# A change to a kernel

A Trainium2 kernel in raw Bass. Each change is traced through the code before it is run; then its result is given, and at the end why.

## The inputs

From the reference program:

~~~python
D_MODEL = 1024
BATCH = 1
SEQ = 2048
DEPTH = 1
DEC_BATCH = 8
DEC_SEQ = 16
PAST_LEN = 1024
CHUNK = 64
Q_BLOCK = 128
FOX_DIM = 64
FOX_HEADS = (D_MODEL // 2) // FOX_DIM
FOX_WIDTH = FOX_HEADS * FOX_DIM
GDN_DK = 128
GDN_DV = 128
GDN_HEADS = (D_MODEL // 2) // GDN_DV
GDN_QK = GDN_HEADS * GDN_DK
GDN_WIDTH = GDN_HEADS * GDN_DV
GDN_CONV_CH = 2 * GDN_QK + GDN_WIDTH
GDN_CONV = 4
MIX_WIDTH = FOX_WIDTH + GDN_WIDTH
D_FF = ((8 * D_MODEL // 3 + 127) // 128) * 128
FFN_CONV = 3
N_IN = 3 * FOX_WIDTH + FOX_HEADS + GDN_CONV_CH + 2 * GDN_HEADS + GDN_WIDTH
EPS = 1e-6
kernel_name = 'hybrid_fox_gdn_convffn_stream_step'
~~~

The reference program's inputs, by name, type and shape:

~~~text
x_prompt: float32 [1, 2048, 1024]
x_sample: float32 [8, 16, 1024]
cache_fox_k: float32 [1, 8, 1024, 8, 64]
cache_fox_v: float32 [1, 8, 1024, 8, 64]
cache_fox_logf: float32 [1, 8, 1024, 8]
state_gdn: float32 [1, 8, 4, 128, 128]
state_gdn_conv: float32 [1, 8, 3, 1536]
state_ffn_conv: float32 [1, 8, 2, 5632]
w_in: float32 [1, 1024, 3600]
b_fox_f: float32 [1, 8]
gdn_conv_w: float32 [1, 4, 1536]
gdn_a_log: float32 [1, 4]
gdn_dt_bias: float32 [1, 4]
gdn_norm_w: float32 [1, 128]
w_o: float32 [1, 1024, 1024]
norm_mix_w: float32 [1, 1024]
norm_ffn_w: float32 [1, 1024]
w_up: float32 [1, 1024, 5632]
ffn_conv_w: float32 [1, 3, 5632]
ffn_conv_b: float32 [1, 5632]
w_down: float32 [1, 2816, 1024]
norm_final_w: float32 [1024]
~~~

## The kernel

This version passes the check below. Parts that the changes do not touch are left out, as marked.

~~~python
from contextlib import ExitStack
import concourse.bass as bass
from concourse import mybir
P = 128
NEG = -1e30
EPS = 1e-6
F32 = mybir.dt.float32
F32R = mybir.dt.float32r
ALU = mybir.AluOpType
ACT = mybir.ActivationFunctionType
AX = mybir.AxisListType
BANK = 512
class Phase:
    def __init__(self, nc, name):
        self.nc, self.name, self.sems, self.stack = nc, name, [], ExitStack()
    def sb(self, name, shape, dt=F32):
        return self.stack.enter_context(self.nc.sbuf_tensor(f"{self.name}_{name}", shape, dt))
    def sem(self, name):
        s = self.nc.alloc_semaphore(f"{self.name}_{name}")
        self.sems.append(s)
        return s
# ... lines 22 to 27 left out
        self.eng, self.sem, self.n = eng, sem, 0
# ... lines 29 to 34 left out
def build_constants(nc, c, first_loads):
    ph = Phase(nc, "const")
    pool_done, sums_done, step_sem = ph.sem("pool_done"), ph.sem("sums_done"), ph.sem("pool_step")
    DB, DS = c["DB"], c["DS"]
# ... lines 39 to 102 left out
def project(nc, c, io, bank):
    ph = Phase(nc, "proj")
    D, FW, FH, GC, GH, GW, CW = (c[k] for k in ("D", "FW", "FH", "GC", "GH", "GW", "CW"))
    DB, DS, SEQ = c["DB"], c["DS"], c["SEQ"]
    KD, NCH, H3 = D // P, GC // P, CW - 1
    GT = 4
    W = GT * P
    NG = SEQ // W
# ... lines 111 to 124 left out
    rows = ph.sb("rows", [P, 4, BANK])
# ... lines 126 to 180 left out
    with nc.Block() as block:
# ... lines 182 to 188 left out
        def _(pe):
            def turn(g, m):
                T, at, s, _ = place(g, m)
                pe.wait_ge(xn_ready, T + 1)
                for h in range(2):
                    pe.wait_ge(xnT_ready, 2 * T + (h + 1))
                    for k in range(HB):
                        mm = pe.transpose(bank[:, h, k * P:(k + 1) * P],
                                          xn[:, s, (h * HB + k) * P:(h * HB + k + 1) * P], c["ident"][:])
                    mm.then_inc(xn_turned, 1)
# ... lines 199 to 254 left out
        def _(act):
# ... lines 256 to 266 left out
            def row_copies(g, m):
                T, _, _, _ = place(g, m)
# ... lines 269 to 279 left out
                nc.scalar.activation(gln[:, 0:tiles], gexp[:, 0:tiles], ACT.Ln, bias=c["ones"][:, 0:1]) \
# ... lines 281 to 293 left out
            def silu(G, g, ch):
                s, width = ch % 2, P if g is None else W
# ... lines 296 to 298 left out
                cols = slice(SEQ, SEQ + P) if g is None else bass.ds(g * W, W)
# ... lines 300 to 351 left out
        def _(dve):
# ... lines 353 to 393 left out
            def conv(G, g, ch):
                s, n, st = ch % 2, NCH * G + ch, 5 * (NCH * G + ch)
                width = P if g is None else W
# ... lines 397 to 463 left out
def delta(nc, c, io, bank):
    ph = Phase(nc, "gdn")
    GH, GC, DK, DV, FW, DB, DS, SEQ = (c[k] for k in ("GH", "GC", "DK", "DV", "FW", "DB", "DS", "SEQ"))
# ... lines 467 to 469 left out
    def wide(name, n=GH):
# ... lines 471 to 481 left out
    nwT, dl, S, oc, osq, on, mixed = (wide(n) for n in ("nwT", "dl", "S", "oc", "osq", "on", "mixed"))
# ... lines 483 to 501 left out
    with nc.Block() as block:
        @block.sync
        def _(sp):
            def load(t, qkv_free, gb_free, z_free):
                rows = bass.ds(t * P, P)
# ... lines 507 to 537 left out
        def _(pe):
            def chunk(t, streams):
                tri, total, mask = (c["tri_s"], c["same_stream"], c["decay_mask_s"]) if streams else \
# ... lines 541 to 543 left out
                def turn(j):
                    for h in range(GH):
                        mm = pe.transpose(bank[:, j, h * P:(h + 1) * P], qkvT[:, j * GH + h, :], c["ident"][:])
                    mm.then_inc(s["tok_turned"], 1)
# ... lines 548 to 634 left out
            def finish_streams(t):
                pe.wait_ge(s["state_loaded"], 16)
                for out, sem, first, second, cols in ((6, "dlT_mm", vb, XT, nwT), (7, "oT_mm", dl, AT, qGT)):
# ... lines 638 to 650 left out
                    mm.then_inc(s[sem], 1)
# ... lines 652 to 667 left out
        def _(act):
            def chunk(t, streams):
# ... lines 670 to 687 left out
                for n, (dst, b) in enumerate(((knT, 5), (kbT, 6), (qnT, 7), (qGT, 1))):
                    act.wait_ge(s["unitT_mm"], 4 * t + (n + 1))
                    nc.scalar.copy(dst[:], heads(b)).then_inc(s["unitT_out"], 1)
                for n in range(2, levels):
                    for a in range(2):
                        act.wait_ge(s["xt_mm"], TR * t + (2 * (n - 2) + a + 1))
                        nc.scalar.copy(half(XT, a), bank_half(3 + a)).then_inc(s["xt_ready"], 1)
                act.wait_ge(s["wt_mm"], t + 1)
                nc.scalar.mul(nwT[:], heads(5), -1.0).then_inc(s["nwt_ready"], 1)
                if streams:
                    act.wait_ge(s["dlT_mm"], 1)
                    nc.scalar.copy(dlT[:], heads(6)).then_inc(s["dlT_ready"], 1)
                    act.wait_ge(s["oT_mm"], 1)
                    nc.scalar.copy(oT[:], heads(7)).then_inc(s["oT_ready"], 1)
                act.wait_ge(s["o_mm"], t + 1)
                act.wait_ge(s["o_scaled"], t + 1)
                nc.scalar.copy(oc[:], heads(0)).then_inc(s["o_out"], 1)
                act.wait_ge(s["o_out"], t + 2)
# ... lines 706 to 714 left out
            act.sem_inc(s["o_out"], 1)
# ... lines 716 to 721 left out
        def _(pool):
# ... lines 723 to 745 left out
                nc.gpsimd.tensor_tensor(XT[:], x0[:], spread(c["ident"][:].unsqueeze(1), [P, GH, P]), ALU.add) \
                    .then_inc(s["xt0_ready"], 1)
            pool.sem_inc(s["mix_stored"], 16)
            pool.sem_inc(s["o_scaled"], 1)
            pool.sem_inc(s["mix_ready"], 1)
# ... lines 751 to 762 left out
        def _(dve):
            def chunk(t, streams):
# ... lines 765 to 769 left out
                tt(gs[:, 2 * GH:], gs[:, GH:2 * GH], gs[:, 0:GH], ALU.subtract).then_inc(s["gsum_v"], 1)
                dve.wait_ge(s["decay_mm"], t + 1)
                tt(dx[:], heads(4), per_head(gs[:, 0:GH]), ALU.subtract).then_inc(s["decay_v"], 1)
# ... lines 773 to 776 left out
                nc.vector.tensor_scalar(f_q[:], unit[:, 0:GH], float(DK) ** -0.5, None, ALU.mult).then_inc(s["fac_v"], 1)
# ... lines 778 to 797 left out
                for a in range(2):
                    dve.wait_ge(s["x0_step"], 2 * t + (a + 1))
                    tt(half(X, a), half(wn, a), spread(c["ident"][:].unsqueeze(1), [P, HH, P]), ALU.add) \
                        .then_inc(s["x_ready"], 1)
                for n in range(1, levels):
# ... lines 803 to 806 left out
                    for a in range(2):
                        dve.wait_ge(s["y_mm"], YR * t + (2 * (n - 1) + a + 1))
                        t_, sem = (X, "x_ready") if n < levels - 1 else (XT, "xt_last")
                        tt(half(t_, a), bank_half(7 if a == 0 else 1), half(t_, a), ALU.add).then_inc(s[sem], 1)
# ... lines 811 to 829 left out
                        dve.wait_ge(s["sb_mm"], b + 1)
                        for h in range(GH):
                            nc.vector.scalar_tensor_tensor(S_s[:, b, h, :], S_s[:, b, h, :], ex_s[:, b, h:h + 1],
                                                           bank[:, 2 + b % 2, h * P:(h + 1) * P], ALU.mult, ALU.add) \
                                .then_inc(s["sb_ready"], 1)
                        if b + 2 < DB:
                            rows_of(b + 2)
            nc.vector.memset(S[:], 0.0).then_inc(s["state_ready"], GH)
            nc.vector.memset(so[:], 1.0).then_inc(s["o_sum"], 1)
            with dve.Fori(0, NC) as t:
                chunk(t, False)
            chunk(NC, True)
    ph.close()
def fox_prompt(nc, c, io, bank):
    ph = Phase(nc, "foxp")
# ... lines 845 to 1057 stand in the diff
    FH, FD, FW, DB, DS, PAST, SEQ = (c[k] for k in ("FH", "FD", "FW", "DB", "DS", "PAST", "SEQ"))
    NP = FW // P
    NK = PAST // P
    GB = 4
    NBK = (NK + GB - 1) // GB
    KW = [min(GB, NK - g * GB) for g in range(NBK)]
    ROWS = 2 * DS
    assert FW == NP * P and 2 * FD == P and NBK <= 2 and FH * DS == P
    k, v = ph.sb("k", [P, 2, NK, FW]), ph.sb("v", [P, 2, NK, FW])
    v_new = ph.sb("v_new", [DS, 2, FW])
    f = ph.sb("f", [P, 2, NK, FH])
    kT = ph.sb("kT", [P, NP, PAST])
    q_tok, k_tok, f_new = ph.sb("q_tok", [P, FW]), ph.sb("k_tok", [P, FW]), ph.sb("f_new", [P, FH])
    qT, kT_new = ph.sb("qT", [P, NP, P]), ph.sb("kT_new", [P, NP, P])
    q_heads = ph.sb("q_heads", [P, 2, NP, P])
    f_after = ph.sb("f_after", [P, NK, FH])
# ... lines 1074 to 1076 left out
    logits = ph.sb("logits", [P, PAST + DS])
    low = ph.sb("low", [P, NBK + 1])
    neg_max, row_sum, inv_sum = (ph.sb(n, [P, 1]) for n in ("nmax", "rsum", "inv"))
    pT, pT_new = ph.sb("pT", [P, NK, P]), ph.sb("pT_new", [DS, P])
    head_rows = ph.sb("head_rows", [DS, P])
    oT, o = ph.sb("oT", [P, NP, P]), ph.sb("o", [P, FW])
    s = {n: ph.sem(n) for n in (
        "new_loaded new_turned new_ready kf_loaded0 kf_loaded1 v_loaded0 v_loaded1 q_ready f_step f_ready kt_mm kt_out_v "
        "kt_out_a s_mm s_out max_ready p_ready inv_ready pn_ready pt_mm pt_out pv_mm o_out o_turned o_ready o_stored"
    ).split()}
    def each_stream(eng, body):
        with eng.Fori(0, DB // 2 - 1) as i:
# ... lines 1089 to 1094 left out
    with nc.Block() as block:
        @block.sync
        def _(sp):
            for dst, src in ((q_tok, io["q_tok"][SEQ:, :]), (k_tok, io["k_s"]), (f_new, io["logf_s"])):
                sp.dma_start(dst[:], src).then_inc(s["new_loaded"], 16)
# ... lines 1100 to 1102 left out
            with sp.Fori(0, DB // 2) as i:
                for a in range(2):
                    b = 2 * i + a
                    sp.wait_ge(s["s_mm"], b + 1)
                    one = bass.ds(b, 1)
                    sp.dma_start(k[:, a], ck[one].rearrange("o p n d -> (o p) n d")).then_inc(s[f"kf_loaded{a}"], 16)
                    sp.dma_start(f[:, a], cf[one].rearrange("o p n h -> (o p) n h")).then_inc(s[f"kf_loaded{a}"], 16)
                    sp.wait_ge(s["pv_mm"], b + 1)
                    sp.dma_start(v[:, a], cv[one].rearrange("o p n d -> (o p) n d")).then_inc(s[f"v_loaded{a}"], 16)
                    sp.dma_start(v_new[:, a], io["v_s"][bass.ds(b * DS, DS), :]).then_inc(s[f"v_loaded{a}"], 16)
            sp.wait_ge(s["o_ready"], 1)
            sp.dma_start(io["mix_tok"][SEQ:, 0:FW], o[:]).then_inc(s["o_stored"], 16)
            sp.wait_ge(s["o_stored"], 16)
        @block.tensor
        def _(pe):
            pe.sem_inc(s["s_mm"], 2)
            pe.sem_inc(s["pv_mm"], 2)
            pe.wait_ge(s["new_loaded"], 48)
            for n, src in enumerate((q_tok, k_tok)):
                for p in range(NP):
                    mm = pe.transpose(bank[:, n, p * P:(p + 1) * P], src[:, p * P:(p + 1) * P], c["ident"][:])
                mm.then_inc(s["new_turned"], 1)
            pe.wait_ge(s["new_ready"], 4)
            def turn_k(i, a):
# ... lines 1127 to 1129 left out
                for n in range(NK):
                    out = "kt_out_v" if n % 2 == 0 else "kt_out_a"
                    pe.wait_ge(s[out], (NK // 2) * b + (n // 2 + 1))
                    for p in range(NP):
                        mm = pe.transpose(bank[:, n % 4, p * P:(p + 1) * P], k[:, a, n, p * P:(p + 1) * P],
                                          c["ident"][:])
                    mm.then_inc(s["kt_mm"], 1)
            def body(i, a, last):
# ... lines 1138 to 1142 left out
                for g in range(NBK):
# ... lines 1144 to 1170 left out
                mm.then_inc(s["pt_mm"], 1)
                pe.wait_ge(s[f"v_loaded{a}"], 32 * i + 32)
                pe.wait_ge(s["pt_out"], 2 * b + 5)
                for p in range(NP):
                    at = bank[:, 7, p * ROWS:(p + 1) * ROWS]
                    rows = slice(p * ROWS, (p + 1) * ROWS)
# ... lines 1177 to 1179 left out
                mm.then_inc(s["pv_mm"], 1)
            turn_k(0, 0)
            each_stream(pe, body)
            pe.wait_ge(s["o_out"], 2 * DB)
# ... lines 1184 to 1187 left out
        def _(act):
            act.sem_inc(s["kt_out_a"], 2)
# ... lines 1190 to 1196 left out
            def body(i, a, last):
                b = 2 * i + a
                act.wait_ge(s["max_ready"], b + 1)
                nc.scalar.activation(logits[:], logits[:], ACT.Exp, scale=-1.0, bias=neg_max[:],
                                     accum_out=row_sum[:]).then_inc(s["p_ready"], 1)
# ... lines 1202 to 1206 left out
        def _(dve):
            tt, cp = nc.vector.tensor_tensor, nc.vector.tensor_copy
            dve.sem_inc(s["kt_out_v"], 2)
            dve.sem_inc(s["pt_out"], 3)
# ... lines 1211 to 1220 left out
            def parts(i, a):
                b = 2 * i + a
                dve.wait_ge(s["s_mm"], b + 1)
                for e in range(2):
                    rows = q_heads[e * FD:(e + 1) * FD, a]
                    dst = bass.AP(tensor=rows.tensor, offset=rows.offset + e * DS,
                                  ap=[list(rows.ap[0]), [P + 2 * DS, NP], [1, DS]])
                    cp(dst, qT[e * FD:(e + 1) * FD, :, bass.ds(b * DS, DS)]).then_inc(s["q_ready"], 1)
                dve.wait_ge(s[f"kf_loaded{a}"], 32 * i + 32)
                dve.wait_ge(s["f_ready"], 2 * b)
                nc.vector.memset(f_after[:, NK - 1, :], 0.0).then_inc(s["f_step"], 1)
                for n in range(NK - 2, -1, -1):
                    dve.wait_ge(s["f_step"], (NK + 1) * b + (NK - 1 - n))
                    tt(f_after[:, n, :], f_after[:, n + 1, :], f[:, a, n + 1, :], ALU.add).then_inc(s["f_step"], 1)
                tt(f_rows[:, a], spread(f_new[:].unsqueeze(2), [P, FH, DS]),
                   spread(c["before_q"][:, bass.ds(b, 1), :], [P, FH, DS]), ALU.mult).then_inc(s["f_step"], 1)
                cp(f_key[:, a], spread(f[:, a].unsqueeze(3), [P, NK, FH, DS])).then_inc(s["f_ready"], 1)
                dve.wait_ge(s["f_step"], (NK + 1) * b + (NK + 1))
# ... lines 1239 to 1247 left out
            def body(i, a, last):
# ... lines 1249 to 1253 left out
                for n, (bk, at, w) in enumerate(pieces):
                    nc.vector.tensor_scalar(logits[:, at:at + w], bank[:, bk, 0:w], -1.0, None, ALU.mult, ALU.min,
                                            accum_out=low[:, n:n + 1]).then_inc(s["s_out"], 1)
                dve.wait_ge(s["s_out"], (NBK + 1) * b + (NBK + 1))
                nc.vector.tensor_reduce(neg_max[:], low[:], AX.X, ALU.min).then_inc(s["max_ready"], 1)
                if not last:
                    copy_k(*following(i, a))
                dve.wait_ge(s["p_ready"], b + 1)
                nc.vector.reciprocal(inv_sum[:], row_sum[:]).then_inc(s["inv_ready"], 1)
                dve.wait_ge(s["inv_ready"], b + 1)
                nc.vector.tensor_scalar(logits[:], logits[:], inv_sum[:], None, ALU.mult) \
                    .then_inc(s["pn_ready"], 1)
                dve.wait_ge(s["pt_mm"], b + 1)
# ... lines 1267 to 1271 left out
                dve.wait_ge(s["pv_mm"], b + 3)
                for e in range(2):
                    src = bank[e * FD:(e + 1) * FD, 7, 0:NP * ROWS].rearrange("p (c t) -> p c t", t=ROWS)
# ... lines 1275 to 1282 left out
def mix(nc, c, io, bank):
    ph = Phase(nc, "mix")
    D, SEQ, NT = c["D"], c["SEQ"], c["NT"]
    M = c["FW"] + c["GW"]
    KD, KM, HB = D // P, M // P, BANK // P
    ND = D // BANK
# ... lines 1289 to 1301 left out
    def rows(t):
# ... lines 1303 to 1447 left out
def ffn_up(nc, c, io, bank):
    ph = Phase(nc, "up")
    D, F2, FC, DB, DS, SEQ = (c[k] for k in ("D", "F2", "FC", "DB", "DS", "SEQ"))
    KD, NF2, H2 = D // P, F2 // P, FC - 1
    NF, R = NF2 // 2, DB * H2 + H2
    RS = DB * H2
    chunks = [(n * BANK, BANK, False) for n in range(SEQ // BANK)] + [(SEQ, P, True)]
    NK, UNITS = len(chunks), 2 * len(chunks)
# ... lines 1456 to 1469 left out
        at = (4 * q + n) * P
# ... lines 1471 to 1492 left out
    with nc.Block() as block:
# ... lines 1494 to 1522 left out
        def _(pe):
# ... lines 1524 to 1534 left out
            def body(i, a, last):
                pe.wait_ge(s["w_split"], 2 * i + (a + 1))
                for n, (col, width, _), unit, _, _ in each_chunk(i, a):
                    cols = slice(col, col + width)
# ... lines 1539 to 1555 left out
        def _(act):
# ... lines 1557 to 1565 left out
            def body(i, a, last):
                for n, (col, width, streams), unit, slot, stores in each_chunk(i, a):
# ... lines 1568 to 1570 left out
                    for e in range(2):
                        act.wait_ge(s["up_mm"], unit + (e + 1 + UNITS))
                        act.wait_ge(s["conv_done"], unit + (e + 1))
                        src = bank[:, pair(n) + e, 0:width]
# ... lines 1575 to 1589 left out
            for part, at in row_parts:
                cols = slice(at, at + part.shape[1])
# ... lines 1592 to 1595 left out
        def _(dve):
# ... lines 1597 to 1613 left out
            def body(i, a, last):
                f = 2 * i + a
                for n, (col, width, streams), unit, slot, _ in each_chunk(i, a):
# ... lines 1617 to 1641 left out
                    nc.vector.tensor_tensor(acc[:, slot, 0, 0:width], acc[:, slot, 0, 0:width],
                                            acc[:, slot, 1, 0:width], ALU.mult).then_inc(s["g_ready"], 1)
# ... lines 1644 to 1647 left out
            for q in range(NF2 // 4):
                dve.wait_ge(s["tail_turned"], q + 1)
                cp(rows_of(q), bank[0:R, 6 + q % 2, :]).then_inc(s["tail_read"], 1)
# ... lines 1651 to 1657 left out
def ffn_down(nc, c, io, bank):
    ph = Phase(nc, "down")
    D, F2, SEQ = c["D"], c["F2"], c["SEQ"]
    NF, TB = F2 // 2 // P, BANK // P
    NB, ND, UT = SEQ // BANK, D // BANK, TB // 2
# ... lines 1663 to 1669 left out
    s = {n: ph.sem(n) for n in (
        "norm_loaded w0_loaded w1_loaded w_hi_ready w_split g0_loaded g1_loaded g_hi_ready g_split g_used down_mm "
        "r_ready squared ln_done rs_ready weighed yn_ready").split()}
    h_loaded, y_stored = ([ph.sem(f"{n}{j}") for j in range(TB)] for n in ("h_loaded", "y_stored"))
# ... lines 1674 to 1696 left out
    with nc.Block() as block:
        @block.sync
        def _(sp):
            def load_w(f, a):
                if not isinstance(f, int) or f >= 2:
                    sp.wait_ge(s["w_split"], f - 1)
                sp.dma_start(y[:, a], io["w_down"][0][bass.ds(f * P, P), :]).then_inc(s[f"w{a}_loaded"], 16)
# ... lines 1704 to 1755 left out
        def split_steps(eng, split_unit, split_w, drain):
            def body(at, following, first):
                def split(at, f, a):
                    if first:
                        split_w(f, a)
                    for q in range(at.units):
                        split_unit(at, f, a, q)
# ... lines 1763 to 1772 left out
        def _(act):
            def split_w(f, a):
                act.wait_ge(s[f"w{a}_loaded"], 8 * (f - a) + 16)
                nc.scalar.copy(w_hi[:, bass.ds(f, 1), :], y[:, a:a + 1]) \
                    .then_inc(s["w_hi_ready"], 1)
            def split_unit(at, f, a, q):
# ... lines 1779 to 1782 left out
                nc.scalar.copy(g_hi[:, at.slot(a, q), 0:n], g_raw[:, a, q * n:(q + 1) * n]) \
                    .then_inc(s["g_hi_ready"], 1)
            def square(at, j):
                act.wait_ge(s["r_ready"], 2 * at.tile0 + (2 * j + 2))
                nc.scalar.activation(bank[:, 2 * j:2 * j + 2, :].rearrange("p a n -> p (a n)"), y[:, j], ACT.Square,
                                     accum_out=ss[:, j:j + 1]).then_inc(s["squared"], 1)
            steps = split_steps(act, split_unit, split_w, square)
            def body(at, following, first):
                steps(at, following, first)
# ... lines 1792 to 1798 left out
            act.sem_inc(s["squared"], TB)
            blocks(act, body)
        @block.vector
        def _(dve):
            def split_w(f, a):
                dve.wait_ge(s["w_hi_ready"], f + 1)
                nc.vector.tensor_tensor(w_lo[:, bass.ds(f, 1), :], y[:, a:a + 1],
                                        w_hi[:, bass.ds(f, 1), :], ALU.subtract).then_inc(s["w_split"], 1)
            def split_unit(at, f, a, q):
                dve.wait_ge(s["g_hi_ready"], at.unit(f, q) + 1)
                n, slot = at.width_of_unit(), at.slot(a, q)
                nc.vector.tensor_tensor(g_lo[:, slot, 0:n], g_raw[:, a, q * n:(q + 1) * n], g_hi[:, slot, 0:n],
                                        ALU.subtract).then_inc(s["g_split"], 1)
            def drain(at, j):
                dve.wait_ge(h_loaded[j], 16 * at.b + 16)
                for n in range(ND):
                    dve.wait_ge(s["down_mm"], 2 * at.tile0 + (2 * j + n + 1))
                    cols = slice(n * BANK, (n + 1) * BANK)
                    nc.vector.tensor_tensor(y[:, j, cols], bank[:, ND * j + n, :], y[:, j, cols], ALU.add) \
                        .then_inc(s["r_ready"], 1)
            dve.sem_inc(s["g_split"], SPLIT_CREDIT)
            blocks(dve, split_steps(dve, split_unit, split_w, drain))
        @block.gpsimd
        def _(pool):
            def load_h(at, j):
                src = io["h_tok"][SEQ:SEQ + P, :] if at.streams else io["h_tok"][bass.ds(at.b * BANK + j * P, P), :]
                pool.dma_start(y[:, j], src).then_inc(h_loaded[j], 16)
            def body(at, following, first):
                for j in range(at.tiles):
# ... lines 1828 to 1834 left out
                    dst = io["y_s"] if at.streams else io["y_p"][bass.ds(at.b * BANK + j * P, P), :]
                    pool.dma_start(dst, y[:, j]).then_inc(y_stored[j], 16)
                if following is not None:
# ... lines 1838 to 1844 left out
                load_h(Place(0, False), j)
            blocks(pool, body)
            for j in range(TB):
                pool.wait_ge(y_stored[j], 16 * (NB + (j == 0)))
    ph.close()
def build(nc, arg, out):
    _, SEQ, D = arg["x_prompt"].shape
    DB, DS, _ = arg["x_sample"].shape
    _, _, PAST, FH, FD = arg["cache_fox_k"].shape
    _, _, GH, DK, DV = arg["state_gdn"].shape
    CW, GC = arg["gdn_conv_w"].shape[1:]
    FC, F2 = arg["ffn_conv_w"].shape[1:]
    c = dict(SEQ=SEQ, D=D, DB=DB, DS=DS, PAST=PAST, FH=FH, FD=FD, FW=FH * FD, GH=GH, DK=DK, DV=DV, GW=GH * DV,
             CW=CW, GC=GC, FC=FC, F2=F2, NT=SEQ // P + 1)
    assert arg["x_prompt"].shape[0] == 1 and DB * DS == P and FH * DS == P and DK == P and DV == P
    TOK = SEQ + P
# ... lines 1861 to 1866 stand in the diff
    io["conv_state"] = arg["state_gdn_conv"].rearrange("l b r n -> (l b r) n")
    io["ffn_state"] = arg["state_ffn_conv"].rearrange("l b r n -> (l b r) n")
    io["y_p"] = out[0].rearrange("a t d -> (a t) d")
    io["y_s"] = out[1].rearrange("a t d -> (a t) d")
    for n, i in (("k_p", 2), ("v_p", 3), ("k_s", 8), ("v_s", 9)):
        io[n] = out[i].rearrange("l a t h d -> (l a t) (h d)")
    for n, i in (("logf_p", 4), ("logf_s", 10), ("conv_p", 6), ("ffn_p", 7), ("conv_s", 12), ("ffn_s", 13)):
        io[n] = out[i].rearrange("l a t h -> (l a t) h")
    io["S_p"], io["S_s"] = out[5][0, 0], out[11][0]
    with ExitStack() as whole:
        bank = whole.enter_context(nc.psum_tensor("bank", [P, 8, BANK], F32))
        c["eps"] = whole.enter_context(nc.sbuf_tensor("eps", [P, 1], F32))
        with ExitStack() as constants:
            def sb(name, shape):
                return constants.enter_context(nc.sbuf_tensor(name, shape, F32))
            for n in ("ones", "ident", "tri", "tri_s", "same_stream", "causal", "after", "decay_mask", "decay_mask_s",
# ... lines 1883 to 1895 left out
def kernel(**inputs):
# ... lines 1897 to 1901 left out
    for name in _INS:
        a = _np.ascontiguousarray(inputs[name])
        arrays[f"in_{name}_dram"] = a
        arg[name] = nc.dram_tensor(f"in_{name}_dram", a.shape, mybir.dt.from_np(a.dtype), kind="ExternalInput").ap()
# ... lines 1906 to 1912 left out
    out = [nc.dram_tensor(f"out_{i}_dram", shape, F32, kind="ExternalOutput").ap() for i, shape in enumerate(outs)]
# ... lines 1914 to 1916 left out
~~~

## The check

Each version is built for the chip and then run in the instruction-level simulator with its race detector on. The run must end, and the outputs must be finite and agree with the reference within bounds. A version can fail by a data race, a semaphore race, a deadlock, NaN or inf, wrong values, a read of memory that it has not written, or a refusal by the build. The simulator fills memory that was never written with NaN and refuses most reads of bytes that still belong to an earlier tile. The race detector takes semaphore waits and drains, with what follows from them, as order. Queue order serves between TensorE's matmuls and transposes, except in the row-tile case below; on another engine it does not order a compute instruction's write after an earlier compute instruction's read, whatever the distance. It also counts as data races, when nothing orders them, two engines on one PSUM bank and 32-partition quadrant, reads included; two matmuls from different row tiles of one tiling mode into one bank and quadrant; and two Pool instructions in which different Q7 cores both read or both write the same 16 partitions, the cores being counted from each operand's start partition. A wait on an engine's compute instruction covers its earlier compute instructions. Most reads of SBUF or PSUM bytes last written under another tensor's name are refused, padding included.

## Change 1, to the kernel above

~~~diff
--- before.py
+++ after.py
@@ -845,213 +845,272 @@
     FH, FD, FW, SEQ = (c[k] for k in ("FH", "FD", "FW", "SEQ"))
     NB = SEQ // P
     GB = 4
-    A = FD + 2
+    KC = FD + 2
     banks_of = [n // GB + 1 for n in range(NB)]
     first = [sum(banks_of[:n]) for n in range(NB)]
     NBK = sum(banks_of)
     NG = NB // GB
-    assert NB % GB == 0 and NBK % 4 == 0 and 2 * NG <= 8
-    ktok, qtok, v = ph.sb("ktok", [P, NB, A]), ph.sb("qtok", [P, NB, A]), ph.sb("v", [P, NB, FD])
-    kT, qT = ph.sb("kT", [A, SEQ]), ph.sb("qT", [A, SEQ])
-    qscale = ph.sb("qscale", [A, 1])
-    f, before, csum = (ph.sb(n, [P, NB, FH]) for n in ("f", "before", "csum"))
+    assert NB % GB == 0 and NBK % 2 == 0 and 2 * FD == P and NB * FH == P and 2 * NG == 8
+    ktok, qtok = ph.sb("ktok", [P, NB, P]), ph.sb("qtok", [P, NB, P])
+    v = ph.sb("v", [P, 2, NB, FD])
+    k_hi, k_lo, q_both, q_hi = (ph.sb(n, [rows, 2, SEQ], F32R) for n, rows in (
+        ("k_hi", P), ("k_lo", KC), ("q_both", P), ("q_hi", KC)))
+    f, before = (ph.sb(n, [P, NB, FH]) for n in ("f", "before"))
+    cneg, c_left = ph.sb("cneg", [P, FH, NB]), ph.sb("c_left", [P, FH, NB])
+    c_top = ph.sb("c_top", [P, FH, NB], F32R)
+    c_rows = ph.sb("c_rows", [P, 2, P], F32R)
     logits = ph.sb("logits", [P, 3, SEQ])
     low, neg_max, row_sum, inv_sum = ph.sb("low", [P, 3, GB]), *(ph.sb(n, [P, 3]) for n in ("nmax", "rsum", "inv"))
     pT = ph.sb("pT", [P, 2, GB, P])
-    o = ph.sb("o", [P, NB, FD])
-    (f_loaded, f_step, c_mm, c_ready, kq_loaded, v_loaded, aug_ready, prep_mm, prep_out_a, prep_out_v, qk_mm,
-     s_out, low_ready, max_ready, p_ready, pt_mm, pt_out_v, pt_out_a, pv_mm, inv_ready, o_out, o_stored) = (
+    o = ph.sb("o", [P, 2, NB, FD])
+    (f_loaded, f_step, c_mm, c_ready, c_turned, c_stored, k_loaded, q_loaded, prep_mm, prep_a,
+     prep_v, ones_ready, qk_mm, s_out, max_ready, p_ready, pt_mm, pt_out_v, pt_out_a, pv_mm, inv_ready, o_out) = (
         ph.sem(n) for n in (
-            "f_loaded f_step c_mm c_ready kq_loaded v_loaded aug_ready prep_mm prep_out_a prep_out_v qk_mm "
-            "s_out low_ready max_ready p_ready pt_mm pt_out_v pt_out_a pv_mm inv_ready o_out o_stored").split())
+            "f_loaded f_step c_mm c_ready c_turned c_stored k_loaded q_loaded prep_mm prep_a "
+            "prep_v ones_ready qk_mm s_out max_ready p_ready pt_mm pt_out_v pt_out_a pv_mm inv_ready o_out").split())
+    v_loaded, crow_loaded, o_stored = ([ph.sem(f"{n}{a}") for a in range(2)] for n in ("v_loaded", "crow_loaded", "o_stored"))
     in_head = "(n p) d -> p n d"
-    HALF = NBK // 2
+    PREP = 2 * NG
+    def prep_bank(h, g):
+        return (3, 0, 1, 2, 4, 5, 6, 7)[g] if h == 0 else 3
     def count(n):
         return banks_of[n] if 0 <= n < NB else 0
     def steps(n):
         return max(count(n), count(n - 2))
+    def prep_at(n):
+        return n - 3 if 3 <= n < 3 + PREP else None
     with nc.Block() as block:
         @block.sync
         def _(sp):
             sp.dma_start(f[:], io["logf_p"].rearrange("(n p) h -> p n h", p=P)).then_inc(f_loaded, 16)
-            with sp.Fori(0, FH) as h:
-                cols = bass.ds(h * FD, FD)
-                sp.wait_ge(prep_mm, 2 * NG * h + 1)
-                sp.dma_start(ktok[:, :, 0:FD], io["k_p"][:, cols].rearrange(in_head, p=P)).then_inc(kq_loaded, 16)
-                sp.dma_start(qtok[:, :, 0:FD], io["q_tok"][0:SEQ, cols].rearrange(in_head, p=P)) \
-                    .then_inc(kq_loaded, 16)
-                sp.wait_ge(pv_mm, NBK * h + 1)
-                sp.dma_start(v[:], io["v_p"][:, cols].rearrange(in_head, p=P)).then_inc(v_loaded, 16)
+            def load_kq(h):
+                cols = slice(h * FD, (h + 1) * FD)
+                if h >= 1:
+                    sp.wait_ge(prep_mm, PREP * (h - 1) + NG)
+                for e in range(2):
+                    sp.dma_start(ktok[:, :, e * FD:(e + 1) * FD], io["k_p"][:, cols].rearrange(in_head, p=P)) \
+                        .then_inc(k_loaded, 16)
+                if h >= 1:
+                    sp.wait_ge(prep_mm, PREP * h)
+                for e in range(2):
+                    sp.dma_start(qtok[:, :, e * FD:(e + 1) * FD], io["q_tok"][0:SEQ, cols].rearrange(in_head, p=P)) \
+                        .then_inc(q_loaded, 16)
+            def load_v(h):
+                cols = slice(h * FD, (h + 1) * FD)
+                if h >= 2:
+                    sp.wait_ge(pv_mm, NBK * (h - 1))
+                sp.dma_start(v[:, h % 2], io["v_p"][:, cols].rearrange(in_head, p=P)).then_inc(v_loaded[h % 2], 16)
+            def load_c(h):
+                if h >= 2:
+                    sp.wait_ge(qk_mm, NBK * (h - 1))
+                sp.dma_start(k_lo[FD:KC, h % 2].bitcast(F32), io["c_rows"][:, h, :]).then_inc(crow_loaded[h % 2], 16)
+            load_kq(0)
+            load_v(0)
+            sp.wait_ge(c_ready, 6)
+            for e in range(2):
+                sp.dma_start(io["c_rows"][e].rearrange("h (n t) -> (h n) t", t=P), c_rows[:, e].bitcast(F32)) \
+                    .then_inc(c_stored, 16)
+            sp.wait_ge(c_stored, 32)
+            load_c(0)
+            for h in range(1, FH):
+                load_kq(h)
+                load_v(h)
+                load_c(h)
         @block.tensor
         def _(pe):
-            pe.sem_inc(prep_mm, 1)
-            pe.sem_inc(pv_mm, 1)
+            def prep(h, g):
+                if g == 0:
+                    pe.wait_ge(k_loaded, 32 * h + 32)
+                if g == NG:
+                    pe.wait_ge(q_loaded, 32 * h + 32)
+                if h >= 1:
+                    pe.wait_ge(prep_a, PREP * h + g)
+                    pe.wait_ge(prep_v, PREP * h + g)
+                src = ktok if g < NG else qtok
+                for b in range(GB):
+                    mm = pe.transpose(bank[:, prep_bank(h, g), b * P:(b + 1) * P], src[:, (g % NG) * GB + b, :],
+                                      c["ident"][:])
+                mm.then_inc(prep_mm, 1)
+            def logit_bank(h, n, j):
+                R = h * NBK + first[n] + j
+                wide = min(GB, n + 1 - j * GB) * P
+                diagonal = j == banks_of[n] - 1
+                keys, cols = slice(j * GB * P, j * GB * P + wide), slice(n * P, (n + 1) * P)
+                if R >= 3:
+                    pe.wait_ge(s_out, R - 2)
+                pe.matmul(bank[:, R % 3, 0:wide], q_both[:, h % 2, cols], k_hi[:, h % 2, keys], start=True, stop=False)
+                mm = pe.matmul(bank[:, R % 3, 0:wide], q_hi[:, h % 2, cols], k_lo[:, h % 2, keys],
+                               start=False, stop=not diagonal)
+                if diagonal:
+                    mm = pe.matmul(bank[:, R % 3, wide - P:wide], c["ident"][:], c["causal"][:], start=False, stop=True)
+                mm.then_inc(qk_mm, 1)
+            def turn(h, n, j):
+                R = h * NBK + first[n] + j
+                if R >= 2:
+                    pe.wait_ge(pt_out_v if R % 2 == 0 else pt_out_a, R // 2)
+                for b in range(min(GB, n + 1 - j * GB)):
+                    at = (j * GB + b) * P
+                    mm = pe.transpose(bank[:, 4 + R % 2, b * P:(b + 1) * P], logits[:, n % 3, at:at + P], c["ident"][:])
+                mm.then_inc(pt_mm, 1)
+            def meet_v(h, n, j):
+                R = h * NBK + first[n] + j
+                pe.wait_ge(pt_out_v if R % 2 == 0 else pt_out_a, R // 2 + 1)
+                for b in range(min(GB, n + 1 - j * GB)):
+                    blk = j * GB + b
+                    mm = pe.matmul(bank[:, 6 + n % 2, 0:FD], pT[:, R % 2, b, :], v[:, h % 2, blk, :],
+                                   start=(blk == 0), stop=(blk == n))
+                mm.then_inc(pv_mm, 1)
             pe.wait_ge(f_loaded, 16)
             pe.wait_ge(f_step, NB)
-            pe.matmul(bank[:, 0, 0:NB * FH], c["tri"][:], f[:].rearrange("p n h -> p (n h)"), start=True, stop=False)
-            pe.matmul(bank[:, 0, 0:NB * FH], c["ones"][:], before[:].rearrange("p n h -> p (n h)"),
+            pe.matmul(bank[:, 3, 0:NB * FH], c["tri"][:], f[:].rearrange("p n h -> p (n h)"), start=True, stop=False)
+            pe.matmul(bank[:, 3, 0:NB * FH], c["ones"][:], before[:].rearrange("p n h -> p (n h)"),
                       start=False, stop=True).then_inc(c_mm, 1)
-            with pe.Fori(0, FH) as h:
-                pe.wait_ge(kq_loaded, 32 * h + 32)
-                pe.wait_ge(aug_ready, 2 * h + 2)
-                pe.wait_ge(s_out, NBK * h + 1)
-                pe.wait_ge(pt_out_a, HALF * h + 1)
-                pe.wait_ge(o_out, NB * h + 1)
-                for g in range(2 * NG):
-                    src = ktok if g < NG else qtok
-                    for b in range(GB):
-                        mm = pe.transpose(bank[0:A, g, b * P:(b + 1) * P], src[:, (g % NG) * GB + b, :], c["ident"][:])
-                    mm.then_inc(prep_mm, 1)
-                pe.wait_ge(prep_out_a, NG * h + NG)
-                pe.wait_ge(prep_out_v, NG * h + NG)
-                pe.wait_ge(v_loaded, 16 * h + 16)
-                def logit_bank(n, j):
-                    r = first[n] + j
-                    width = min(GB, n + 1 - j * GB) * P
-                    diagonal = j == banks_of[n] - 1
-                    if r >= 4:
-                        pe.wait_ge(s_out, NBK * h + (r - 4 + 2))
-                    mm = pe.matmul(bank[:, r % 4, 0:width], qT[:, n * P:(n + 1) * P],
-                                   kT[:, j * GB * P:j * GB * P + width], start=True, stop=not diagonal)
-                    if diagonal:
-                        mm = pe.matmul(bank[:, r % 4, width - P:width], c["ident"][:], c["causal"][:],
-                                       start=False, stop=True)
-                    mm.then_inc(qk_mm, 1)
-                def turn(n, j):
-                    r = first[n] + j
-                    if r >= 2:
-                        out = pt_out_v if r % 2 == 0 else pt_out_a
-                        pe.wait_ge(out, HALF * h + ((r - 2) // 2 + 2))
-                    for b in range(min(GB, n + 1 - j * GB)):
-                        at = (j * GB + b) * P
-                        mm = pe.transpose(bank[:, 4 + r % 2, b * P:(b + 1) * P], logits[:, n % 3, at:at + P],
-                                          c["ident"][:])
-                    mm.then_inc(pt_mm, 1)
-                def meet_v(n, j):
-                    r = first[n] + j
-                    pe.wait_ge(pt_out_v if r % 2 == 0 else pt_out_a, HALF * h + (r // 2 + 2))
-                    for b in range(min(GB, n + 1 - j * GB)):
-                        blk = j * GB + b
-                        mm = pe.matmul(bank[:, 6 + n % 2, 0:FD], pT[:, r % 2, b, :], v[:, blk, :],
-                                       start=(blk == 0), stop=(blk == n))
-                    mm.then_inc(pv_mm, 1)
+            pe.wait_ge(c_ready, 3)
+            pe.transpose(bank[:, 0, 0:P], c_top[:].bitcast(F32).rearrange("p h n -> p (h n)"), c["ident"][:])
+            pe.transpose(bank[:, 0, P:2 * P], c_left[:].rearrange("p h n -> p (h n)"), c["ident"][:]) \
+                .then_inc(c_turned, 1)
+            pe.wait_ge(c_ready, 5)
+            for g in range(PREP):
+                prep(0, g)
+            pe.wait_ge(ones_ready, 1)
+            for h in range(FH):
+                pe.wait_ge(prep_a, PREP * h + PREP)
+                pe.wait_ge(prep_v, PREP * h + PREP)
+                pe.wait_ge(crow_loaded[h % 2], 16 * (h // 2) + 16)
+                pe.wait_ge(v_loaded[h % 2], 16 * (h // 2) + 16)
                 left = None
                 for n in range(NB + 2):
                     m = n - 2
                     for j in range(steps(n)):
                         if j < count(n):
-                            logit_bank(n, j)
+                            logit_bank(h, n, j)
                         if j == 0 and left is not None:
-                            meet_v(*left)
+                            meet_v(h, *left)
                         if j == 0 and m >= 0:
                             pe.wait_ge(p_ready, NB * h + (m + 1))
-                            if m >= 2:
-                                pe.wait_ge(o_out, NB * h + (m - 2 + 2))
+                            if NB * h + m >= 2:
+                                pe.wait_ge(o_out, NB * h + (m - 1))
                         if j < count(m):
-                            turn(m, j)
+                            turn(h, m, j)
                             if j >= 1:
-                                meet_v(m, j - 1)
+                                meet_v(h, m, j - 1)
+                    if prep_at(n) is not None and h + 1 < FH:
+                        prep(h + 1, prep_at(n))
                     if m >= 0:
                         left = m, count(m) - 1
-                meet_v(*left)
+                meet_v(h, *left)
         @block.scalar
         def _(act):
-            act.sem_inc(pt_out_a, 1)
-            with act.Fori(0, FH) as h:
-                for g in range(NG):
-                    act.wait_ge(prep_mm, 2 * NG * h + (g + 2))
-                    nc.scalar.copy(kT[:, g * BANK:(g + 1) * BANK], bank[0:A, g, :]).then_inc(prep_out_a, 1)
+            def keep_hi(h, g):
+                act.wait_ge(prep_mm, PREP * h + (g + 1))
+                src, cols = bank[:, prep_bank(h, g), :], slice((g % NG) * BANK, (g % NG + 1) * BANK)
+                if g < NG:
+                    nc.scalar.copy(k_hi[:, h % 2, cols], src).then_inc(prep_a, 1)
+                else:
+                    nc.scalar.mul(q_both[:, h % 2, cols], src, float(FD) ** -0.5)
+                    nc.scalar.mul(q_hi[0:FD, h % 2, cols], src[0:FD], float(FD) ** -0.5).then_inc(prep_a, 1)
+            def turned_out(h, m):
+                for j in range(banks_of[m]):
+                    R = h * NBK + first[m] + j
+                    if R % 2:
+                        wide = min(GB, m + 1 - j * GB)
+                        act.wait_ge(pt_mm, R + 1)
+                        if R >= 2:
+                            act.wait_ge(pv_mm, R - 1)
+                        nc.scalar.copy(pT[:, 1, 0:wide, :], bank[:, 5, 0:wide * P].rearrange("p (b k) -> p b k", k=P)) \
+                            .then_inc(pt_out_a, 1)
+            act.wait_ge(c_mm, 1)
+            nc.scalar.mul(cneg[:], bank[:, 3, 0:NB * FH].rearrange("p (n h) -> p h n", h=FH), -1.0).then_inc(c_ready, 1)
+            act.wait_ge(c_ready, 1)
+            nc.scalar.copy(c_top[:], cneg[:]).then_inc(c_ready, 1)
+            act.wait_ge(c_turned, 1)
+            act.wait_ge(c_ready, 3)
+            nc.scalar.copy(c_rows[:], bank[:, 0, 0:2 * P].rearrange("p (e t) -> p e t", t=P)).then_inc(c_ready, 3)
+            for g in range(PREP):
+                keep_hi(0, g)
+            for h in range(FH):
                 for n in range(NB + 2):
                     if n >= 2:
-                        m = n - 2
-                        for j in range(banks_of[m]):
-                            r = first[m] + j
-                            if r % 2:
-                                width = min(GB, m + 1 - j * GB)
-                                act.wait_ge(pt_mm, NBK * h + (r + 1))
-                                if r >= 2:
-                                    act.wait_ge(pv_mm, NBK * h + (r - 2 + 2))
-                                nc.scalar.copy(pT[:, 1, 0:width, :],
-                                               bank[:, 5, 0:width * P].rearrange("p (b k) -> p b k", k=P)) \
-                                    .then_inc(pt_out_a, 1)
+                        turned_out(h, n - 2)
                     if n < NB:
-                        L = (n + 1) * P
-                        act.wait_ge(max_ready, NB * h + (n + 1))
+                        at, L = NB * h + n, (n + 1) * P
+                        act.wait_ge(max_ready, at + 1)
                         nc.scalar.activation(logits[:, n % 3, 0:L], logits[:, n % 3, 0:L], ACT.Exp, scale=-1.0,
                                              bias=neg_max[:, n % 3:n % 3 + 1],
                                              accum_out=row_sum[:, n % 3:n % 3 + 1]).then_inc(p_ready, 1)
-                act.wait_ge(o_out, NB * h + (NB + 1))
-                act.dma_start(io["mix_tok"][0:SEQ, bass.ds(h * FD, FD)].rearrange(in_head, p=P), o[:]) \
-                    .then_inc(o_stored, 16)
-            act.wait_ge(o_stored, 16 * (FH + 1))
+                    if prep_at(n) is not None and h + 1 < FH:
+                        keep_hi(h + 1, prep_at(n))
+                act.wait_ge(o_out, NB * (h + 1))
+                act.dma_start(io["mix_tok"][0:SEQ, h * FD:(h + 1) * FD].rearrange(in_head, p=P), o[:, h % 2]) \
+                    .then_inc(o_stored[h % 2], 16)
+            for a in range(2):
+                act.wait_ge(o_stored[a], 16 * (FH // 2))
         @block.vector
         def _(dve):
-            dve.sem_inc(s_out, 1)
-            dve.sem_inc(pt_out_v, 1)
-            dve.sem_inc(o_out, 1)
-            dve.sem_inc(o_stored, 16)
-            nc.vector.memset(ktok[:, :, FD:FD + 1], 1.0)
-            nc.vector.memset(qtok[:, :, FD + 1:A], 1.0)
-            nc.vector.memset(qscale[:], float(FD) ** -0.5)
+            def keep_lo(h, g):
+                src, cols = bank[:, prep_bank(h, g), :], slice((g % NG) * BANK, (g % NG + 1) * BANK)
+                dve.wait_ge(prep_a, PREP * h + (g + 1))
+                if g < NG:
+                    nc.vector.tensor_tensor(k_lo[0:FD, h % 2, cols], src[0:FD], k_hi[0:FD, h % 2, cols], ALU.subtract) \
+                        .then_inc(prep_v, 1)
+                else:
+                    low_rows = q_both[FD:P, h % 2, cols]
+                    nc.vector.scalar_tensor_tensor(low_rows, src[FD:P], float(FD) ** -0.5, low_rows.bitcast(F32), ALU.mult,
+                                                   ALU.subtract).then_inc(prep_v, 1)
+            def logits_out(h, n, j):
+                s, R = n % 3, h * NBK + first[n] + j
+                wide = min(GB, n + 1 - j * GB) * P
+                dve.wait_ge(qk_mm, R + 1)
+                if NB * h + n >= 3 and j == 0:
+                    dve.wait_ge(pt_mm, h * NBK + first[n - 2] if n >= 3 else (h - 1) * NBK + (first + [NBK])[NB + n - 2])
+                nc.vector.tensor_scalar(logits[:, s, j * BANK:j * BANK + wide], bank[:, R % 3, 0:wide],
+                                        -1.0, None, ALU.mult, ALU.min, accum_out=low[:, s, j:j + 1]).then_inc(s_out, 1)
+            def turned_out(h, m, j):
+                R = h * NBK + first[m] + j
+                wide = min(GB, m + 1 - j * GB)
+                dve.wait_ge(pt_mm, R + 1)
+                if R >= 2:
+                    dve.wait_ge(pv_mm, R - 1)
+                nc.vector.tensor_copy(pT[:, 0, 0:wide, :], bank[:, 4, 0:wide * P].rearrange("p (b k) -> p b k", k=P)) \
+                    .then_inc(pt_out_v, 1)
+            def finish(h, m):
+                at, s = NB * h + m, m % 3
+                dve.wait_ge(p_ready, at + 1)
+                nc.vector.reciprocal(inv_sum[:, s:s + 1], row_sum[:, s:s + 1]).then_inc(inv_ready, 1)
+                dve.wait_ge(inv_ready, at + 1)
+                dve.wait_ge(pv_mm, NBK * h + (first[m] + banks_of[m]))
+                if m == 0 and h >= 2:
+                    dve.wait_ge(o_stored[h % 2], 16 * (h // 2))
+                nc.vector.tensor_scalar(o[:, h % 2, m, :], bank[:, 6 + m % 2, 0:FD], inv_sum[:, s:s + 1], None, ALU.mult) \
+                    .then_inc(o_out, 1)
+            nc.vector.memset(q_hi[FD:KC].bitcast(F32), 1.0).then_inc(ones_ready, 1)
             nc.vector.memset(before[:, 0, :], 0.0).then_inc(f_step, 1)
             dve.wait_ge(f_loaded, 16)
             for n in range(1, NB):
                 dve.wait_ge(f_step, n)
                 nc.vector.tensor_tensor(before[:, n, :], before[:, n - 1, :], f[:, n - 1, :], ALU.add) \
                     .then_inc(f_step, 1)
-            nc.vector.memset(qscale[FD:A], 1.0).then_inc(f_step, 1)
-            dve.wait_ge(c_mm, 1)
-            nc.vector.tensor_copy(csum[:].rearrange("p n h -> p (n h)"), bank[:, 0, 0:NB * FH]).then_inc(c_ready, 1)
-            dve.wait_ge(c_ready, 1)
-            dve.wait_ge(f_step, NB + 1)
-            with dve.Fori(0, FH) as h:
-                hc = bass.ds(h, 1)
-                dve.wait_ge(prep_mm, 2 * NG * h + 1)
-                nc.vector.tensor_copy(qtok[:, :, FD:FD + 1], csum[:, :, hc]).then_inc(aug_ready, 1)
-                nc.vector.tensor_scalar(ktok[:, :, FD + 1:A], csum[:, :, hc], -1.0, None, ALU.mult) \
-                    .then_inc(aug_ready, 1)
-                for g in range(NG):
-                    dve.wait_ge(prep_mm, 2 * NG * h + (NG + g + 2))
-                    nc.vector.tensor_scalar(qT[:, g * BANK:(g + 1) * BANK], bank[0:A, NG + g, :], qscale[:], None,
-                                            ALU.mult).then_inc(prep_out_v, 1)
-                def finish(m):
-                    dve.wait_ge(p_ready, NB * h + (m + 1))
-                    nc.vector.reciprocal(inv_sum[:, m % 3:m % 3 + 1], row_sum[:, m % 3:m % 3 + 1]) \
-                        .then_inc(inv_ready, 1)
-                    dve.wait_ge(inv_ready, NB * h + (m + 1))
-                    dve.wait_ge(pv_mm, NBK * h + (first[m] + banks_of[m] + 1))
-                    if m == 0:
-                        dve.wait_ge(o_stored, 16 * h + 16)
-                    nc.vector.tensor_scalar(o[:, m, :], bank[:, 6 + m % 2, 0:FD], inv_sum[:, m % 3:m % 3 + 1],
-                                            None, ALU.mult).then_inc(o_out, 1)
+            dve.wait_ge(c_ready, 2)
+            nc.vector.tensor_tensor(c_left[:], cneg[:], c_top[:], ALU.subtract).then_inc(c_ready, 1)
+            for g in range(PREP):
+                keep_lo(0, g)
+            for h in range(FH):
                 for n in range(NB + 2):
                     s, m = n % 3, n - 2
                     for j in range(steps(n)):
                         if j < count(n):
-                            r = first[n] + j
-                            width = min(GB, n + 1 - j * GB) * P
-                            dve.wait_ge(qk_mm, NBK * h + (r + 1))
-                            if n >= 3 and j == 0:
-                                dve.wait_ge(pt_mm, NBK * h + first[n - 2])
-                            nc.vector.tensor_scalar(logits[:, s, j * BANK:j * BANK + width], bank[:, r % 4, 0:width],
-                                                    -1.0, None, ALU.mult, ALU.min, accum_out=low[:, s, j:j + 1]) \
-                                .then_inc(s_out, 1)
+                            logits_out(h, n, j)
                         if j == 0 and m >= 1:
-                            finish(m - 1)
+                            finish(h, m - 1)
                         if j < count(m) and (first[m] + j) % 2 == 0:
-                            r = first[m] + j
-                            width = min(GB, m + 1 - j * GB)
-                            dve.wait_ge(pt_mm, NBK * h + (r + 1))
-                            if r >= 2:
-                                dve.wait_ge(pv_mm, NBK * h + (r - 2 + 2))
-                            nc.vector.tensor_copy(pT[:, 0, 0:width, :],
-                                                  bank[:, 4, 0:width * P].rearrange("p (b k) -> p b k", k=P)) \
-                                .then_inc(pt_out_v, 1)
+                            turned_out(h, m, j)
                     if n < NB:
-                        dve.wait_ge(s_out, NBK * h + (first[n] + banks_of[n] + 1))
+                        dve.wait_ge(s_out, NBK * h + (first[n] + banks_of[n]))
                         nc.vector.tensor_reduce(neg_max[:, s:s + 1], low[:, s, 0:banks_of[n]], AX.X, ALU.min) \
                             .then_inc(max_ready, 1)
-                finish(NB - 1)
+                    if prep_at(n) is not None and h + 1 < FH:
+                        keep_lo(h + 1, prep_at(n))
+                finish(h, NB - 1)
     ph.close()
 def fox_sample(nc, c, io, bank):
     ph = Phase(nc, "foxs")
@@ -1861,6 +1920,7 @@
     scratch = {n: nc.dram_tensor(f"scratch_{n}", s, F32, kind="Internal").ap() for n, s in (
         ("q_tok", (TOK, FH * FD)), ("z_tok", (TOK, GH * DV)), ("gb_tok", (TOK, 2 * GH)), ("gch", (GC, TOK)),
         ("mix_tok", (TOK, FH * FD + GH * DV)), ("h_tok", (TOK, D)), ("g", (F2 // 2, TOK)))}
+    scratch["c_rows"] = nc.dram_tensor("scratch_c_rows", (2, c["FH"], SEQ), F32, kind="Internal").ap()
     io = dict(arg, **scratch)
     io["x_p"] = arg["x_prompt"].rearrange("a t d -> (a t) d")
     io["x_s"] = arg["x_sample"].rearrange("a t d -> (a t) d")
~~~

### Trace

1. The hunks in order.
- Setup: `KC = 66`, new asserts. `ktok`/`qtok` become [P,16,128]. `v` and `o` get two slots. New F32R `k_hi`, `k_lo`, `q_both`, `q_hi`, each with two head slots, plus `cneg`, `c_left`, `c_top`, `c_rows`. The semaphore list changes, with pairs for v, c rows and o.
- SP: the loop is unrolled by head and a DRAM round trip through `c_rows` is added.
- PE: prep of head h+1 runs inside head h on bank 3. Logits use banks 0-2, pT uses 4/5, PV uses 6/7.
- ACT: `keep_hi`, the c chain, the exps, odd turns and o stores.
- DVE: `keep_lo`, logits, even turns and finishes. The initial credits are gone.
- build: DRAM `scratch_c_rows` (2, 8, 2048).

2. Constants. NB=16 and banks_of is 1,1,1,1,2,...,4, so NBK=40 (even), NG=4, PREP=8, NB*FH=128. Every assert holds. Space in KiB: tokens 16, v 8, F32R 64, logits 24, pT 4, o 8, small ones about 4, near 128 in all. Constants come on top. The total cannot be fully formed, but the distance to about 208 is wide.

3. The c chain. PE writes bank 3 after `f_step` 16 (one memset and fifteen adds). ACT writes `cneg` (c_ready 1), waits for it, and writes `c_top` (2). DVE waits for 2 and writes `c_left` (3). PE waits for 3 and transposes both into bank 0. ACT waits for `c_turned` and for 3, then copies `c_rows` with +3, giving 6. Could a different increment meet a wait? PE's `wait_ge(c_ready, 5)` and SP's 6 are reachable only by the +3, and the +3 is behind PE's and DVE's earlier waits through `c_turned`. The increments are totally ordered.

4. DRAM trip. `c_rows[(h n), e, t]` goes to `[e]` viewed as `(h n) t`. The h stride 2048 equals 16*128, so the grouping is legal. SP waits for `c_stored` 32 before `load_c(0)`, as the Trainium skill's page on DMA: Bandwidth & Descriptors demands for a DMA that reads what another wrote. `io` is built after the scratch entry is added.

5. Arithmetic. `k_hi` rows 0-63 and 64-127 both hold rounded k, because ktok carries k twice. `q_both` holds rounded q/8 on top and the remainder below. The first matmul therefore gives (q_hi+q_lo)·k_hi. The second gives q_hi·k_lo plus 1·(-c top) plus 1·(-c left). Is the missing +c_q a fault? It is constant along a query row, and `neg_max` is taken from the same logits, so softmax removes it. The scale 1/8 is a power of two, so `src*scale - hi` is exact. The dropped q_lo·k_lo is second order.

6. First-time bytes. `q_hi[64:66]` for both slots comes from the memset, and PE waits for `ones_ready`. `k_lo[64:66]` comes from `load_c`, waited for by `crow_loaded[h % 2]` at 16*(h//2)+16. Both halves of ktok/qtok are loaded before the 32h+32 waits. `q_hi[0:64]` and both halves of `q_both` are written before `prep_a`/`prep_v` reach 8h+8.

7. Prep banks. prep(0,g) uses 3,0,1,2,4,5,6,7, one each. Bank 3's old reader and bank 0's old reader are both behind c_ready 5. Later heads use bank 3 only, with waits for 8h+g on both semaphores. For h=1, g=0 that is 8 and 8, and for g=7 it is 15 and 15. DVE reads the bank after ACT because `keep_lo` waits for `prep_a` 8h+g+1. ACT's first q write has no increment, but the increment of the second covers it. There is no ACT/DVE conflict on the bank.

8. Head slots. Writing `k_hi` slot (h+1)%2 during head h needs head h-1's matmuls finished. ACT waits for `prep_mm`, a later PE instruction, which covers them. DVE follows through `prep_a`. DVE's older reads of `k_hi` and writes of `low_rows` are covered because PE waited for `prep_v` before prep.

9. SP reuse. k for h=1 waits for prep_mm 4, q waits for 8. For h=2 they are 12 and 16. `load_v(2)` waits for pv_mm 40 and `load_c(2)` for qk_mm 40, both the end of head 0. Does SP's serial order block anyone? prep(2) in head 1 needs `load_kq(2)`, issued after prep_mm 16, which head 0 reaches at n=10. `load_kq(3)` stands behind the end of head 0 and is needed in head 2. No cycle arises. No completion wait is shared by loads of two heads in flight, since each next load on one semaphore follows PE's use of the last one on it.

10. Logit ring of three. R=3 waits for s_out 1 and R=40 waits for 38: item R-3 is out. Parity for pT: R=40 waits for pt_out_v 20, R=41 for pt_out_a 20. meet_v waits for one more. pT reuse waits for pv_mm R-1, the meet of R-2. All these count across heads.

11. Logit slots across heads. The question is n=0, h=1: slot 0 was last used by n=15, yet the wait is for `first[14]`, only the turns through 13. That wait alone is too weak. The preceding `finish(0, 15)` on DVE waits for pv_mm 40, which covers every turn of head 0. For n=1, the last user is 13 and the wait `first[15]` suffices. For n=2, the user is 14 and the wait is 40. The gap is closed by `finish`.

12. Small slots. For `low` and `neg_max`, rewriting follows pt_mm, hence p_ready and max_ready of n-3. `row_sum`: exp(n) waits for max_ready(n), issued after finish(n-3). `inv_sum`: reciprocal(m) waits for p_ready(m), which lies behind max_ready(m) and so behind finish(m-3). Across heads, finish(15) precedes everything.

13. PV banks. m=0, h=1 waits for o_out 15, which is finish(14). m=1 waits for 16, m=2 for 17. `o` slot reuse: h=2 waits for o_stored[0] 16, and the last wait is 64 for four stores. The final store of head h waits for 16(h+1).

14. Deadlock by a middle trip, n=6, h=0. PE: logit(6,0), meet(3,last), p_ready of 4, o_out 3, turn(4,0), and so on, then prep(1,3) needing prep 11. DVE: logits(6,0), then finish(3) needing that meet. Its `keep_lo(1,3)` comes last and needs ACT after exp(6), which needs `max_ready` issued just before. ACT's turned_out(4) precedes exp(6). Each wait points to something earlier. The tail n=16,17 has steps 4 and no prep, and ends alike.

15. Operand legality. K=66 and K=128 both start at row 0 and need more than 64 rows, so no second row tile appears. Partition starts are 0 or 64. DVE's subtract takes one PSUM and one SBUF tensor. The +3 increment resembles the printed `GH` increment. One point stays open: `k_lo[FD:KC]` and `q_hi[FD:KC]` are filled by a DMA and a memset through `bitcast(F32)` and read as F32R. The values are already rounded (`c_rows` is F32R, and 1.0 is exact). Whether the builder demands a rounding producer, the Trainium skill does not say.

16. Weighing. Orders, counts, banks and arithmetic all close. The riskiest new access is the logits slot 0 rewrite at a head's start, closed by `dve.wait_ge(pv_mm, NBK * h + (first[m] + banks_of[m]))` in the previous head's `finish`. The residual doubt is a build refusal over the F32R bitcast fills. The forecast is a pass.

Verdict before the run: it passes the check (chance of passing: 80 in 100).

### Result

The version passed the check. It also gave the right result on a Trainium2 chip.

## Why change 1 passed

A near version failed with a semaphore race:

~~~text
SemaphoreRace: DVE (I-10039) waits for semaphore $122 foxp_o_stored >= 16, which can be met by Activation (I-8616) (incremented it to 16) and also by Activation (I-8730) (incremented it to 32): on hardware the wait may pass after either.
~~~

From that version to this one:

~~~diff
--- before.py
+++ after.py
@@ -865,10 +865,9 @@
     o = ph.sb("o", [P, 2, NB, FD])
     (f_loaded, f_step, c_mm, c_ready, c_turned, c_stored, k_loaded, q_loaded, prep_mm, prep_a,
-     prep_v, ones_ready, qk_mm, s_out, max_ready, p_ready, pt_mm, pt_out_v, pt_out_a, pv_mm, inv_ready, o_out, o_stored) = (
+     prep_v, ones_ready, qk_mm, s_out, max_ready, p_ready, pt_mm, pt_out_v, pt_out_a, pv_mm, inv_ready, o_out) = (
         ph.sem(n) for n in (
             "f_loaded f_step c_mm c_ready c_turned c_stored k_loaded q_loaded prep_mm prep_a "
-            "prep_v ones_ready qk_mm s_out max_ready p_ready pt_mm pt_out_v pt_out_a pv_mm inv_ready o_out "
-            "o_stored").split())
-    v_loaded, crow_loaded = ([ph.sem(f"{n}{a}") for a in range(2)] for n in ("v_loaded", "crow_loaded"))
+            "prep_v ones_ready qk_mm s_out max_ready p_ready pt_mm pt_out_v pt_out_a pv_mm inv_ready o_out").split())
+    v_loaded, crow_loaded, o_stored = ([ph.sem(f"{n}{a}") for a in range(2)] for n in ("v_loaded", "crow_loaded", "o_stored"))
     in_head = "(n p) d -> p n d"
     PREP = 2 * NG
@@ -1044,6 +1043,7 @@
                 act.wait_ge(o_out, NB * (h + 1))
                 act.dma_start(io["mix_tok"][0:SEQ, h * FD:(h + 1) * FD].rearrange(in_head, p=P), o[:, h % 2]) \
-                    .then_inc(o_stored, 16)
-            act.wait_ge(o_stored, 16 * FH)
+                    .then_inc(o_stored[h % 2], 16)
+            for a in range(2):
+                act.wait_ge(o_stored[a], 16 * (FH // 2))
         @block.vector
         def _(dve):
@@ -1081,5 +1081,5 @@
                 dve.wait_ge(pv_mm, NBK * h + (first[m] + banks_of[m]))
                 if m == 0 and h >= 2:
-                    dve.wait_ge(o_stored, 16 * (h - 1))
+                    dve.wait_ge(o_stored[h % 2], 16 * (h // 2))
                 nc.vector.tensor_scalar(o[:, h % 2, m, :], bank[:, 6 + m % 2, 0:FD], inv_sum[:, s:s + 1], None, ALU.mult) \
                     .then_inc(o_out, 1)
~~~

The place most easily broken is the reuse of an `o` slot while its store may still be reading it. DVE's `finish(2, 0)` follows `finish(1, 15)`, so the stores of head 0 and head 1 may both be in flight by then.

With one semaphore, `dve.wait_ge(o_stored, 16 * (h - 1))` asks at head 2 for 16 increments of either store. The message names exactly that: `foxp_o_stored >= 16`, met by an Activation increment to 16 and by another to 32, likely the stores of heads 0 and 1.

Here `.then_inc(o_stored[h % 2], 16)` and `dve.wait_ge(o_stored[h % 2], 16 * (h // 2))` count one slot each. `o_stored[0]` receives heads 0, 2, 4 and 6. Store 2 is issued only after `act.wait_ge(o_out, NB * (h + 1))` reaches 48, hence after DVE's wait for 16 in `finish(2, 0)`. Two stores of one slot are never in flight together, and head 6 waits for 48 in the same way.

The rule comes from the message and from the Trainium skill on DMA: two DMAs in flight on one semaphore can fill early a wait that counts only one of them, so in-flight slots that are waited for one at a time each need their own. Splitting it removed the reported race.

The trace in hindsight. The forecast was right. Step 13 treats the deciding place, but only by value: "h=2 waits for o_stored[0] 16, and the last wait is 64 for four stores". Both numbers recount correctly. It never asks whether another store can feed that wait; the in-flight argument of step 9 covers loads only.

The recounts of steps 10, 11 and 13 agree with the code: `s_out` 38, `pt_out_v` 20, `first[14]` = 32 and `first[15]` = 36.

Step 2 leaves the space total open because constants are left out, and step 15 leaves the F32R fills through `bitcast(F32)` open. The pass and the chip run settle both for this kernel.

To carry over. When a change double-buffers a tile that DMAs store, check for each wait on the store semaphore whether a store that the wait does not count can be in flight together with those it counts; matching totals alone do not show which store has finished.
